# A change to a kernel

A Trainium2 kernel in Tile for eight cores. Each change is traced through the code before it is run; then its result is given, and at the end why.

## The inputs

From the reference program:

~~~python
D_MODEL = 1024
BATCH = 1
SEQ = 512
DEPTH = 1
ATT_PATTERNS = ((128, 1), (512, 4), (2048, 16))
ATT_GROUPS = len(ATT_PATTERNS)
ATT_HEADS = 8
ATT_HEAD_DIM = 64
ATT_WIDTH = ATT_HEADS * ATT_HEAD_DIM
ATT_BLOCK = 128
RWKV_WIDTH = D_MODEL
RWKV_HEAD_DIM = 64
RWKV_HEADS = RWKV_WIDTH // RWKV_HEAD_DIM
DECAY_LORA = 64
AAA_LORA = 64
GATE_LORA = 160
D_FF = 2816
CONV_WIDTH = 3
N_BRANCHES = 2
ATT_IN = ATT_GROUPS * 3 * ATT_WIDTH
RWKV_IN = 3 * RWKV_WIDTH + DECAY_LORA + AAA_LORA + GATE_LORA
GATE_IN = N_BRANCHES * D_MODEL
N_IN = ATT_IN + RWKV_IN + GATE_IN
RMS_EPS = 1e-6
GN_EPS = 64e-5
kernel_name = 'hybrid_dilated_attn_rwkv7_convffn_adaln'
_drawn_inputs = setup_float32
def setup_float32(seed: int = 0) -> dict:
    key = jax.random.key(0)
    ks = iter(jax.random.split(key, 32))
    f32 = jnp.float32
    L, D, C = DEPTH, D_MODEL, RWKV_WIDTH
    def nrm(shape, scale):
        return jax.random.normal(next(ks), shape, f32) * scale
    ramp = (jnp.arange(C, dtype=f32) / (C - 1)) ** 0.85
    inputs = {}
    inputs['x'] = nrm((BATCH, SEQ, D), 1.0)
    inputs['c'] = nrm((BATCH, D), 1.0)
    inputs['w_ada'] = nrm((L, D, 6 * D), 0.3 * D ** -0.5)
    inputs['b_ada'] = nrm((L, 6 * D), 0.02)
    inputs['norm1_w'] = 1.0 + nrm((L, D), 0.05)
    inputs['w_in'] = nrm((L, D, N_IN), D ** -0.5)
    inputs['b_gate'] = nrm((L, GATE_IN), 0.1)
    inputs['mu_shift'] = jax.random.uniform(next(ks), (L, RWKV_IN), f32)
    inputs['w0'] = -6.5 + 5.0 * ramp + nrm((L, C), 0.1)
    inputs['w2'] = nrm((L, DECAY_LORA, C), 0.1 * DECAY_LORA ** -0.5)
    inputs['a0'] = nrm((L, C), 0.1)
    inputs['a2'] = nrm((L, AAA_LORA, C), AAA_LORA ** -0.5)
    inputs['g2'] = nrm((L, GATE_LORA, C), GATE_LORA ** -0.5)
    inputs['k_k'] = 0.85 + nrm((L, C), 0.05)
    inputs['k_a'] = 1.0 + nrm((L, C), 0.05)
    inputs['r_k'] = nrm((L, RWKV_HEADS, RWKV_HEAD_DIM), 0.1)
    inputs['lnx_w'] = 1.0 + nrm((L, C), 0.05)
    inputs['lnx_b'] = nrm((L, C), 0.02)
    inputs['w_att_out'] = nrm((L, ATT_WIDTH, D), ATT_WIDTH ** -0.5)
    inputs['w_rwkv_out'] = nrm((L, C, D), C ** -0.5)
    inputs['w_o'] = nrm((L, D, D), D ** -0.5)
    inputs['norm2_w'] = 1.0 + nrm((L, D), 0.05)
    inputs['w_up'] = nrm((L, D, 2 * D_FF), D ** -0.5)
    inputs['conv_w'] = nrm((L, CONV_WIDTH, 2 * D_FF), CONV_WIDTH ** -0.5)
    inputs['conv_b'] = nrm((L, 2 * D_FF), 0.02)
    inputs['w_down'] = nrm((L, D_FF, D), D_FF ** -0.5)
    inputs['norm_f_w'] = 1.0 + nrm((D,), 0.05)
    return inputs
def setup_float32(seed=0):
    import zlib
    import numpy as np
    out = dict(_drawn_inputs(seed))
    spreads = {}
    factors = {'b_ada': 3.007,
     'norm1_w': 5.862,
     'b_gate': 8.0,
     'w2': 64.0,
     'a0': 8.0,
     'k_k': 200.0,
     'k_a': 7.638,
     'lnx_w': 200.0,
     'lnx_b': 200.0,
     'norm2_w': 29.544,
     'conv_b': 64.0,
     'w0': 6.216}
    for name, (base, spread) in spreads.items():
        noise = np.random.default_rng([zlib.crc32(name.encode()), seed]).standard_normal(out[name].shape)
        drawn = base * np.exp(spread * noise) if base else spread * noise
        out[name] = __import__('jax').numpy.asarray(drawn.astype(out[name].dtype))
    for name, factor in factors.items():
        out[name] = (out[name] * factor).astype(out[name].dtype)
    return out
def setup_inputs():
    return {k: jnp.asarray(v).astype(jnp.bfloat16) for k, v in setup_float32(0).items()}
~~~

## The kernel

This version passes the check below. Parts that the changes do not touch are left out, as marked.

~~~python
import concourse.bass as bass
from concourse import mybir
BF = mybir.dt.bfloat16
F32 = mybir.dt.float32
AF = mybir.ActivationFunctionType
ALU = mybir.AluOpType
AX = mybir.AxisListType
PSUM = bass.MemoryType.PSUM
GROUPS = [list(range(8))]
ALL = ("core_a", "core_b", "hbm")
ATT_IN = 4608
LOW = ATT_IN + 3072
GATE = LOW + 288
NEG = -1.0e9
def input_shard_spec():
    s = {n: (None, ALL) for n in ("w0", "a0", "k_k", "k_a", "lnx_w", "lnx_b", "b_gate")}
    s["r_k"] = (None, ALL, None)
    s["w2"] = (None, None, ALL)
    s["a2"] = (None, None, ALL)
    s["g2"] = (None, None, ALL)
    s["w_down"] = (None, ALL, None)
    return s
def kernel(tc, ins, outs):
    nc = tc.nc
    pid = nc.partition_id()
    out = outs[0]
    V, S, P, T = nc.vector, nc.scalar, nc.gpsimd, nc.tensor
    mm = T.matmul
    def bc(ap, axis, n):
        a = ap.unsqueeze(axis)
        shp = list(a.shape)
        shp[axis] = n
        return a.to_broadcast(shp)
    with tc.sbuf_pool(name="sb", bufs=1) as sb, tc.tile_pool(name="wk", bufs=2) as wk, \
            tc.tile_pool(name="psa", bufs=4, space=PSUM) as psa, \
            tc.tile_pool(name="psr", bufs=4, space=PSUM) as psr:
        def pA():
            return psa.tile([128, 512], F32, name="pa", tag="pa")
# ... lines 39 to 75 stand in the diff
            nc.sync.dma_start(out=t[:], in_=w_in[0, :, bass.ds(off, n)].rearrange("(k p) c -> p k c", p=128))
            return t
        wlo = wload("wlo", LOW, 288, 0)
        wk_ = wload("wkk", ATT_IN + 1024, 128, 128)
        wr_ = wload("wrr", ATT_IN, 128, 128)
        wv_ = wload("wvv", ATT_IN + 2048, 128, 128)
        wat = sb.tile([128, 8, 9, 64], BF, name="wat", tag="wat")
        for gs in (0, 1, 2, 3, 4, 5, 6, 7, 8):
            nc.sync.dma_start(out=wat[:, :, gs, :], in_=w_in[0, :, bass.ds(pid * 64 + gs * 512, 64)].rearrange("(k p) c -> p k c", p=128))
        wg_ = wload("wgt", GATE, 256, 256)
        wad2 = sb.tile([128, 8, 512], BF, name="wad2", tag="wad2")
# ... lines 87 to 110 stand in the diff
        P.memset(bones[64:128, 64:128], 1.0)
        ones = sb.tile([128, 128], BF, name="ones")
        P.memset(ones[:], 1.0)
        i64 = sb.tile([128, 64], BF, name="i64")
        V.tensor_tensor(i64[:], ident[:, 0:64], ident[:, 64:128], op=ALU.add)
        cmat = sb.tile([128, 128], BF, name="cmat")
        V.scalar_tensor_tensor(cmat[:], bones[:], -1.0 / 64, ident[:], ALU.mult, ALU.add)
        def sel(t, pat, base, cm, fill, op=ALU.is_ge):
            P.affine_select(out=t, in_=t, compare_op=op, fill=fill, base=base, pattern=pat, channel_multiplier=cm)
        mNU = sb.tile([128, 64], BF, name="mNU")
        mNL = sb.tile([128, 64], BF, name="mNL")
        mIU = sb.tile([128, 64], BF, name="mIU")
        P.memset(mNU[:], -1.0)
        P.memset(mNL[:], -1.0)
        P.memset(mIU[:], 1.0)
        for h in range(2):
            r = slice(64 * h, 64 * h + 64)
            sel(mNU[r], [[1, 64]], -1, -1, 0.0)
            sel(mNL[r], [[-1, 64]], -1, 1, 0.0)
            sel(mIU[r], [[1, 64]], 0, -1, 0.0)
        lvl = {}
        for b in (1, 2, 4, 8, 16, 32):
            n = 64 // b
            m2 = wk.tile([128, 128], BF, name="m2", tag="m2")
            P.memset(m2[:], 0.0)
            v = m2[:].rearrange("p (n r) -> p n r", r=2 * b)[:, :, 0:b]
            P.memset(v, 1.0)
# ... lines 138 to 140 left out
            P.tensor_tensor(m[:], m2[:, 0:64], m2[:, 64:128], op=ALU.add)
# ... lines 142 to 144 left out
        P.memset(m2[:], 0.0)
        v = m2[:].rearrange("p (n r) -> p n r", r=2)[:, :, 1:2]
        P.memset(v, 1.0)
        sel(v, [[-2, 64], [0, 1]], 0, 1, 0.0, ALU.is_equal)
        P.tensor_tensor(lv1t[:], m2[:, 0:64], m2[:, 64:128], op=ALU.add)
        mC = sb.tile([128, 128], BF, name="mC")
        mCt = sb.tile([128, 128], BF, name="mCt")
        mB = sb.tile([128, 128], BF, name="mB")
        mBt = sb.tile([128, 128], BF, name="mBt")
        for t in (mC, mCt):
            P.memset(t[:], 0.0)
        sel(mC[:], [[-1, 128]], 0, 1, NEG)
        sel(mCt[:], [[1, 128]], 0, -1, NEG)
        e4 = sb.tile([4, 128], BF, name="e4")
        P.memset(e4[:], 0.0)
        sel(e4[:].rearrange("p (n r) -> p n r", r=4), [[0, 32], [-1, 4]], 0, 1, 1.0, ALU.not_equal)
        pe4 = pA()
        mm(pe4[:, 0:128], e4[:], e4[:], start=True, stop=True)
        V.tensor_scalar(mB[:], pe4[:, 0:128], -NEG, NEG, op0=ALU.mult, op1=ALU.add)
        V.tensor_tensor(mBt[:], mB[:], mCt[:], op=ALU.min)
        V.tensor_tensor(mB[:], mB[:], mC[:], op=ALU.min)
# ... lines 166 to 185 stand in the diff
            return every
        ad1 = ada(wad1, 2, "ad1")
        ada1 = sb.tile([128, 16], F32, name="ada1")
# ... lines 189 to 195 stand in the diff
        for a in range(4):
            j = wk.tile([128, 1024], BF, name="junk", tag="junk")
            if a % 2 == 0:
# ... lines 199 to 240 stand in the diff
            V.scalar_tensor_tensor(z[0:M, 1:512], ps[0:M, 0:511], mu[0:M, i:i + 1], z[0:M, 1:512], ALU.mult, ALU.add)
            return z
        zwa = shifted(lambda k: wlo[:, k, 0:128], 128, 3, "zwa")
        zk = shifted(lambda k: wk_[:, k, :], 128, 1, "zk")
        zr = shifted(lambda k: wr_[:, k, :], 128, 0, "zr")
        zv = shifted(lambda k: wv_[:, k, :], 128, 2, "zv")
        S.activation(zwa[0:64, :], zwa[0:64, :], AF.Tanh)
        pw = pR()
        mm(pw[:], w2a2[0:64, :], zwa[0:64, :], start=True, stop=True)
        pa_ = pR()
        mm(pa_[:], w2a2[64:128, :], zwa[64:128, :], start=True, stop=True)
        thw = sb.tile([128, 512], F32, name="thw", tag="thw")
        S.activation(thw[:], pw[:], AF.Tanh, scale=0.5, bias=hw0[:, 0:1])
        tha = sb.tile([128, 512], BF, name="tha")
        S.activation(tha[:], pa_[:], AF.Tanh, scale=0.5, bias=hw0[:, 1:2])
        CD = -0.5 * 0.6065306597126334
# ... lines 257 to 274 stand in the diff
        emL = sb.tile([128, 512], BF, name="emL")
        S.activation(emL[:], L[:], AF.Exp, scale=-1.0)
        kmod = sb.tile([128, 512], BF, name="kmod")
# ... lines 278 to 291 stand in the diff
        V.tensor_tensor(rt[:], c8(zr), eL[:, :, 1:65], op=ALU.mult)
        HR = [slice(0, 64), slice(64, 128)]
        def pair(dst, lhs, rhs, cs=range(8), start=True, stop=True):
            for c in cs:
                for h in range(2):
                    r = HR[h]
                    mm(dst(r, c), lhs(r, c), rhs(r, c), start=start, stop=stop)
        def c3(ps):
            return ps[:].rearrange("p (a b) -> p a b", b=64)
        def g3(t):
            return lambda r, c: t[r, c, :]
        def masked(l, r, m, nm):
            ps = pR()
            p3 = c3(ps)
            pair(lambda q, c: p3[q, c, :], g3(l), g3(r))
            t = sb.tile([128, 8, 64], BF, name=nm)
            V.tensor_tensor(t[:], p3, bc(m[:], 1, 8), op=ALU.mult)
            return t
        N = masked(bt, at, mNU, "Nu")
        D = masked(at, bt, mNL, "Dl")
        aT = sb.tile([128, 8, 128], BF, name="aT")
# ... lines 313 to 315 left out
        zv3 = c8(zv)
        def transposed(srcs):
            ps = psr.tile([128, 2, 8, 64], BF, name="pr", tag="pr")
            for i, s in enumerate(srcs):
                for c in range(8):
                    for h in range(2):
                        r = HR[h]
                        T.transpose(ps[r, i, c, :], s[r, c, :], ident[r, r])
            return ps
        p1 = transposed((zv3, kt))
        S.activation(vT[:], p1[:, 0, :, :], AF.Copy)
        S.activation(kT[:], p1[:, 1, :, :], AF.Copy)
        AkT = masked(kt, at, mNU, "AkT")
        p2 = transposed((at, bt))
        S.activation(aT[:, :, 0:64], p2[:, 0, :, :], AF.Copy, scale=-1.0)
        S.activation(bT[:], p2[:, 1, :, :], AF.Copy)
        AbR = masked(bt, rt, mIU, "AbR")
        AkR = masked(kt, rt, mIU, "AkR")
        i64b = bc(i64[:], 1, 8)
        Tm = wk.tile([128, 8, 64], BF, name="Tm", tag="Tm")
        Qm = wk.tile([128, 8, 64], BF, name="Qm", tag="Qm")
        V.tensor_tensor(Tm[:], D[:], bc(lvl[1][:], 1, 8), op=ALU.mult)
        V.tensor_tensor(Tm[:], Tm[:], i64b, op=ALU.add)
        V.tensor_tensor(Qm[:], N[:], bc(lv1t[:], 1, 8), op=ALU.mult)
        V.tensor_tensor(Qm[:], Qm[:], i64b, op=ALU.add)
        for b in (2, 4, 8, 16, 32):
# ... lines 342 to 344 left out
            for hf in range(2):
                cs = range(4 * hf, 4 * hf + 4)
                cl = slice(4 * hf, 4 * hf + 4)
                px = pR()
                x3 = px[:, 0:256].rearrange("p (a b) -> p a b", b=64)
                pair(lambda r, c: x3[r, c - 4 * hf, :], g3(N), g3(Tm), cs)
                V.tensor_tensor(X[:, cl, :], x3, bc(lvl[b][:], 1, 4), op=ALU.mult)
                pq = pR()
                q3 = pq[:, 0:256].rearrange("p (a b) -> p a b", b=64)
                for c in cs:
                    for h in range(2):
                        r = HR[h]
                        mm(q3[r, c - 4 * hf, :], X[r, c, :], Qm[r, c, :], start=True, stop=False)
                        mm(q3[r, c - 4 * hf, :], ident[r, r], Qm[r, c, :], start=False, stop=True)
                S.activation(Qn[:, cl, :], q3, AF.Copy)
                if b < 32:
                    pt = pR()
                    t3 = pt[:, 0:256].rearrange("p (a b) -> p a b", b=64)
                    pair(lambda r, c: t3[r, c - 4 * hf, :], g3(Qm), g3(X), cs)
                    V.tensor_tensor(Tn[:, cl, :], t3, Tm[:, cl, :], op=ALU.add)
            Tm, Qm = Tn, Qn
        pz = pR()
        z3 = c3(pz)
        pair(lambda r, c: z3[r, c, :], g3(AkT), g3(vT))
        S.activation(aT[:, :, 64:128], z3, AF.Copy)
        UW = sb.tile([128, 8, 128], BF, name="UW", tag="UW")
        for hf in range(2):
            pu = pR()
            u3 = pu[:].rearrange("p (a b) -> p a b", b=128)
            cs = range(4 * hf, 4 * hf + 4)
            pair(lambda r, c: u3[r, c - 4 * hf, :], g3(Qm), g3(aT), cs)
            if hf == 0:
                S.activation(UW[:, 0:4, :], u3, AF.Copy)
# ... lines 378 to 381 left out
        pm = pR()
# ... lines 383 to 385 left out
        V.tensor_tensor(MT[:], m3, i64b, op=ALU.add)
        pg = pR()
        G3 = c3(pg)
        for c in range(7):
            for h in range(2):
                r = HR[h]
                mm(G3[r, c, :], bT[r, c, :], W(r, c), start=True, stop=False)
                mm(G3[r, c, :], kT[r, c, :], vT[r, c, :], start=False, stop=True)
        pr2 = pR()
# ... lines 395 to 397 left out
        V.tensor_tensor(RT[:], r3, rt[:], op=ALU.add)
        Sb = sb.tile([128, 8, 64], BF, name="Sb")
        GP = sb.tile([128, 7, 64], F32, name="GP")
        V.tensor_tensor(GP[:], G3[:, 0:7, :], eL[:, 0:7, 64:65].to_broadcast([128, 7, 64]), op=ALU.mult)
        V.tensor_copy(Sb[:, 1, :], GP[:, 0, :])
        pch = pR()
        C3 = c3(pch)
        for c in range(1, 7):
            for h in range(2):
                r = HR[h]
                mm(C3[r, c, :], MT[r, c, :], Sb[r, c, :], start=True, stop=True)
            V.scalar_tensor_tensor(Sb[:, c + 1, :], C3[:, c, :], eL[:, c, 64:65], GP[:, c, :], ALU.mult, ALU.add)
        py = pR()
        y3 = c3(py)
        for c in range(8):
            for h in range(2):
                r = HR[h]
                mm(y3[r, c, :], W(r, c), AbR[r, c, :], start=(c == 0), stop=False)
                mm(y3[r, c, :], vT[r, c, :], AkR[r, c, :], start=False, stop=False)
                if c > 0:
                    mm(y3[r, c, :], Sb[r, c, :], RT[r, c, :], start=False, stop=(c == 7))
        zg0 = shifted(lambda k: wlo[:, k, 128:256], 128, 4, "zg0")
        zg1 = shifted(lambda k: wlo[:, k, 256:288], 32, 5, "zg1")
        S.activation(zg0[:], zg0[:], AF.Tanh, scale=0.5)
        S.activation(zg1[0:32, :], zg1[0:32, :], AF.Tanh, scale=0.5)
        V.tensor_scalar(zg0[:], zg0[:], 0.5, 0.5, op0=ALU.mult, op1=ALU.add)
        V.tensor_scalar(zg1[0:32, :], zg1[0:32, :], 0.5, 0.5, op0=ALU.mult, op1=ALU.add)
        pgt = pA()
        mm(pgt[:], g2[:, 0, :], zg0[:], start=True, stop=False)
        mm(pgt[:], g2[0:32, 1, :], zg1[0:32, :], start=False, stop=True)
        gsb = sb.tile([128, 512], BF, name="gsb")
        S.activation(gsb[:], pgt[:], AF.Copy)
        rk = sb.tile([128, 512], BF, name="rk")
        V.scalar_tensor_tensor(rk[:], zr[:], pvf[:, 6:7], kmod[:], ALU.mult, ALU.mult)
        pb = pA()
        mm(pb[:], bones[:], rk[:], start=True, stop=True)
        bon = sb.tile([128, 512], BF, name="bon")
        V.tensor_tensor(bon[:], pb[:], zv[:], op=ALU.mult)
        V.tensor_scalar(bon[:], bon[:], pvf[:, 5:6], None, op0=ALU.add)
        V.tensor_tensor(bon[:], bon[:], gsb[:], op=ALU.mult)
        V.tensor_scalar(gsb[:], gsb[:], pvf[:, 4:5], None, op0=ALU.mult)
        ysb = sb.tile([128, 512], BF, name="ysb")
        S.activation(ysb[:], py[:], AF.Copy)
        pc = pR()
        mm(pc[:], cmat[:], ysb[:], start=True, stop=True)
        ysq = sb.tile([128, 512], BF, name="ysq")
        S.activation(ysq[:], pc[:], AF.Square)
        pvr = pR()
        mm(pvr[:], bones[:], ysq[:], start=True, stop=True)
        rst = sb.tile([128, 512], F32, name="rst", tag="rn")
        S.activation(rst[:], pvr[:], AF.Ln, scale=1.0 / 64, bias=gneps[:, 0:1])
        S.activation(rst[:], rst[:], AF.Exp, scale=-0.5)
        orw = sb.tile([128, 512], BF, name="orw")
# ... lines 451 to 481 stand in the diff
        for ti, tl in enumerate(tiles):
            ps = pA()
            for j, (g, i, kk) in enumerate(tl):
                o = ps[:, 128 * j:128 * j + 128]
                mm(o, gsl(qa[0:64, g, :], g, i), gsl(ka[0:64, g, :], g, kk), start=True, stop=False)
                mm(o, ident[:], (mCt if ti == 1 else mB if ti == 3 else mC)[:], start=False, stop=True)
            n = len(tl)
            V.tensor_reduce(mx[:, 4 * ti + 4 - n:4 * ti + 4], ps[:, 0:128 * n].rearrange("p (a b) -> p a b", b=128), axis=AX.X, op=ALU.max)
        V.tensor_tensor(mx[:, 1:4], mx[:, 1:4], mx[:, 5:8], op=ALU.max)
        prow = [pA() for _ in range(3)]
# ... lines 492 to 498 stand in the diff
        V.tensor_scalar(qa[64:65, :, :], bc(mrow[64:65, :], 1, 3), -1.0, None, op0=ALU.mult)
        po = pA()
        pT = []
        for ti, tl in enumerate(tiles):
            ps = pA()
            for j, (g, i, kk) in enumerate(tl):
                o = ps[:, 128 * j:128 * j + 128]
                mm(o, gsl(ka[:, g, :], g, kk), gsl(qa[:, g, :], g, i), start=True, stop=False)
                mm(o, ident[:], (mC if ti == 1 else mBt if ti == 3 else mCt)[:], start=False, stop=True)
            n = len(tl)
            p = sb.tile([128, 4, 128], BF, name=f"pT{ti}")
            S.activation(p[:, 0:n, :], ps[:, 0:128 * n].rearrange("p (a b) -> p a b", b=128), AF.Exp)
            for j, (g, i, kk) in enumerate(tl):
                mm(gsl(po[:], g, i), va[:, 4 * g + kk, :], p[:, j, :], start=(ti == 0 and j == 0), stop=(ti == 3 and j == 3))
        den = sb.tile([64, 512], F32, name="den", tag="mrow")
        S.activation(den[:], po[64:128, :], AF.Ln)
        S.activation(den[:], den[:], AF.Exp, scale=-1.0)
# ... lines 516 to 537 stand in the diff
            wo.append(sb.tile([128, 2, 1024], BF, name=f"wo{q}", tag=("wad1", "wgt", "wlo", "wo3")[q]))
            nc.sync.dma_start(out=wo[q][:], in_=ins["w_o"][0, 256 * q:256 * q + 256, :].rearrange("(k p) c -> p k c", p=128))
        wup = sb.tile([128, 8, 2, 352], BF, name="wup", tag="wat")
        for hf in range(2):
            nc.sync.dma_start(out=wup[:, :, hf, :], in_=ins["w_up"][0, :, bass.ds(pid * 352 + hf * 2816, 352)].rearrange("(k p) c -> p k c", p=128))
# ... lines 543 to 548 stand in the diff
            T.transpose(pt[:, k, :], xo[:, 128 * k:128 * k + 128], ident[0:64, 0:64])
        V.tensor_copy(xoT[:], pt[:])
        orr = sb.tile([128, 8, 64], BF, name="orr")
        a2a(orr[:], orw[:].rearrange("p (s f) -> p s f", s=8), "R p S f -> S p R f")
        gflat = gtr[:].rearrange("p r t f -> p (r t) f")
        pya = pA()
        ya3 = c3(pya)
        for d in range(8):
            for k in range(8):
                mm(ya3[:, d, :], wao[:, k, 128 * d:128 * d + 128], oar[:, k, :], start=(k == 0), stop=(k == 7))
        za = sb.tile([128, 8, 64], BF, name="za", tag="at")
        V.scalar_tensor_tensor(za[:], gflat[:, 0:8, :], 1.0, ya3, ALU.add, ALU.mult)
        pyr = pR()
        yr3 = c3(pyr)
        for d in range(8):
            for k in range(8):
                mm(yr3[:, d, :], wro[:, k, 128 * d:128 * d + 128], orr[:, k, :], start=(k == 0), stop=(k == 7))
        zz = sb.tile([128, 8, 64], BF, name="zz", tag="bt")
        V.scalar_tensor_tensor(zz[:], gflat[:, 8:16, :], 1.0, yr3, ALU.add, ALU.mult)
        V.tensor_tensor(zz[:], zz[:], za[:], op=ALU.add)
        pw2 = pR()
        w3 = c3(pw2)
        for d in range(8):
# ... lines 572 to 589 stand in the diff
        h2a = sb.tile([128, 8, 8, 64], BF, name="h2a", tag="xt")
        with tc.collective(replica_groups=GROUPS, shared_outs=[h2a[:]], sems=1) as cc:
            (rs,) = cc.sems
            inc = cc.remote_dma_broadcast_einops(h2a[:], h2[:], remote_sem=rs, repeat="R p k f -> S p R k f")
            cc.wait_inc(rs, inc, acquire=[h2a[:]])
        x2h = sb.tile([128, 8, 64], BF, name="x2h", tag="rt")
        x2l = sb.tile([128, 8, 64], BF, name="x2l", tag="kn")
        P.tensor_copy(x2h[:], x2[:])
        P.tensor_tensor(x2l[:], x2[:], x2h[:], op=ALU.subtract)
        pf = [pR(), pR()]
        for d in range(8):
# ... lines 601 to 608 stand in the diff
            M = MS[m]
            u = []
            for hf in range(2):
                ps = pA()
# ... lines 613 to 627 stand in the diff
            fs = fsb[:, hf]
            fr = frb[:, hf]
            for d4 in range(4):
                d = 4 * hf + d4
                ps = pA()
                for m in range(3):
                    mm(ps[:], wdn[0:MS[m], m, 128 * d:128 * d + 128], act[0:MS[m], m, :], start=(m == 0), stop=(m == 2))
                src = ps[:].rearrange("p (s f) -> p s f", s=8)
                if d % 2 == 0:
                    S.activation(fs[:, :, d4, :], src, AF.Identity, scale=gt2[:, d:d + 1])
                else:
                    V.tensor_scalar(fs[:, :, d4, :], src, gt2[:, d:d + 1], None, op0=ALU.mult)
            a2a(fr, fs, "R p S d f -> S p R d f")
            for d4 in range(4):
                o = pf[hf][0:64, 128 * d4:128 * d4 + 128]
                for r in range(8):
                    mm(o, fr[:, r, d4, :], ident[:], start=False, stop=(r == 7 and d4 == 3))
        sf = sb.tile([64, 4], F32, name="sf")
        for hf in range(2):
            j = wk.tile([64, 512], BF, name="junkf", tag="junkf")
            S.activation(j[:], pf[hf][0:64, :], AF.Square, accum_out=sf[:, hf:hf + 1])
        P.tensor_tensor(sf[:, 2:3], sf[:, 0:1], sf[:, 1:2], op=ALU.add)
        P.tensor_scalar(sf[:, 2:3], sf[:, 2:3], 1.0 / 1024, 1e-6, op0=ALU.mult, op1=ALU.add)
        P.tensor_tensor(sf[:, 3:4], sf[:, 2:3], mhalf[0:64, 0:1], op=ALU.pow)
# ... lines 652 to 660 stand in the diff
~~~

## The check

Each version is built for the chip and then run in the instruction-level simulator with its race detector on. The run must end, and the outputs must be finite and agree with the reference within bounds. A version can fail by a data race, a semaphore race, a deadlock, NaN or inf, wrong values, a read of memory that it has not written, or a refusal by the build. The simulator fills memory that was never written with NaN and refuses most reads of bytes that still belong to an earlier tile. Tile gives a tile its slot at its first write; tiles of one tag take their slots in the order in which the code first writes them, while other ready work may be reordered; a deadlock over slots is found when the kernel is built.

## Change 1, to the kernel above

~~~diff
--- before.py
+++ after.py
@@ -39,37 +39,33 @@
         def pR():
             return psr.tile([128, 512], F32, name="pr", tag="pr")
         w_in = ins["w_in"]
-        crow = sb.tile([128, 8], BF, name="crow")
-        nc.sync.dma_start(out=crow[:], in_=ins["c"][0].rearrange("(t p) -> p t", p=128))
+        rowA = sb.tile([72, 128], BF, name="rowA")
+        nc.sync.dma_start(out=rowA[0:8, :], in_=ins["c"][0].rearrange("(t p) -> t p", p=128))
         wad1 = sb.tile([128, 8, 256], BF, name="wad1", tag="wad1")
         nc.sync.dma_start(out=wad1[:], in_=ins["w_ada"][0, :, bass.ds(pid * 256, 256)].rearrange("(k p) c -> p k c", p=128))
+        nc.sync.dma_start(out=rowA[8:16, :], in_=ins["norm1_w"][0].rearrange("(t p) -> t p", p=128))
+        nc.sync.dma_start(out=rowA[16:24, :], in_=ins["norm2_w"][0].rearrange("(t p) -> t p", p=128))
+        nc.sync.dma_start(out=rowA[24:72, :], in_=ins["b_ada"][0].rearrange("(t p) -> t p", p=128))
         xt = sb.tile([128, 4, 1024], BF, name="xt", tag="xt")
         xr = ins["x"][0].rearrange("(a p) d -> a p d", p=128)
         for a in range(4):
             nc.scalar.dma_start(out=xt[:, a, :], in_=xr[a])
-        def vec(name, ap, shape):
-            t = sb.tile(shape, BF, name=name)
-            nc.gpsimd.dma_start(out=t[:], in_=ap)
-            return t
-        n1w = vec("n1w", ins["norm1_w"][0].rearrange("(t p) -> p t", p=128), [128, 8])
-        bada = vec("bada", ins["b_ada"][0].rearrange("(t p) -> p t", p=128), [128, 48])
+        rowB = sb.tile([15, 128], BF, name="rowB")
+        V.memset(rowB[:], 0.0)
         mu_s = ins["mu_shift"][0]
-        mu3 = vec("mu3", mu_s[0:3072].rearrange("(t q) -> q t", t=3)[bass.ds(pid * 128, 128), :], [128, 3])
-        mul = sb.tile([128, 3], BF, name="mul")
-        P.memset(mul[:], 0.0)
-        nc.gpsimd.dma_start(out=mul[:, 0:2], in_=mu_s[3072:3328].rearrange("(t p) -> p t", p=128))
-        nc.gpsimd.dma_start(out=mul[0:32, 2:3], in_=mu_s[3328:3360].rearrange("(t p) -> p t", p=32))
-        pv = sb.tile([128, 8], BF, name="pv")
+        nc.scalar.dma_start(out=rowB[9:12, :], in_=mu_s[0:3072].rearrange("(t q) -> t q", t=3)[:, bass.ds(pid * 128, 128)])
+        nc.scalar.dma_start(out=rowB[12:14, :], in_=mu_s[3072:3328].rearrange("(t p) -> t p", p=128))
+        nc.scalar.dma_start(out=rowB[14:15, 0:32], in_=mu_s[3328:3360].rearrange("(t p) -> t p", p=32))
         for i, n in enumerate(("w0", "a0", "k_k", "k_a", "lnx_w", "lnx_b")):
-            nc.gpsimd.dma_start(out=pv[:, i:i + 1], in_=ins[n][0].rearrange("(t p) -> p t", p=128))
-        nc.gpsimd.dma_start(out=pv[:, 6:7], in_=ins["r_k"][0].rearrange("h e -> (h e)").rearrange("(t p) -> p t", p=128))
-        bg = vec("bg", ins["b_gate"][0].rearrange("(t p) -> p t", p=128), [128, 2])
+            nc.scalar.dma_start(out=rowB[i:i + 1, :], in_=ins[n][0].rearrange("(t p) -> t p", p=128))
+        nc.scalar.dma_start(out=rowB[6:7, :], in_=ins["r_k"][0].rearrange("h e -> (h e)").rearrange("(t p) -> t p", p=128))
+        nc.scalar.dma_start(out=rowB[7:9, :], in_=ins["b_gate"][0].rearrange("(t p) -> t p", p=128))
         w2a2 = sb.tile([128, 128], BF, name="w2a2")
-        nc.gpsimd.dma_start(out=w2a2[0:64, :], in_=ins["w2"][0])
-        nc.gpsimd.dma_start(out=w2a2[64:128, :], in_=ins["a2"][0])
+        nc.scalar.dma_start(out=w2a2[0:64, :], in_=ins["w2"][0])
+        nc.scalar.dma_start(out=w2a2[64:128, :], in_=ins["a2"][0])
         g2 = sb.tile([128, 2, 128], BF, name="g2")
-        nc.gpsimd.dma_start(out=g2[:, 0, :], in_=ins["g2"][0, 0:128, :])
-        nc.gpsimd.dma_start(out=g2[0:32, 1, :], in_=ins["g2"][0, 128:160, :])
+        nc.scalar.dma_start(out=g2[:, 0, :], in_=ins["g2"][0, 0:128, :])
+        nc.scalar.dma_start(out=g2[0:32, 1, :], in_=ins["g2"][0, 128:160, :])
         def wload(name, col, n, dyn):
             t = sb.tile([128, 8, n], BF, name=name, tag=name)
             off = (pid * dyn + col) if dyn else col
@@ -87,24 +83,23 @@
         nc.sync.dma_start(out=wad2[:], in_=ins["w_ada"][0, :, bass.ds(pid * 512 + 2048, 512)].rearrange("(k p) c -> p k c", p=128))
         xo = sb.tile([64, 1024], BF, name="xo")
         nc.sync.dma_start(out=xo[:], in_=ins["x"][0, bass.ds(pid * 64, 64), :])
-        n2w = vec("n2w", ins["norm2_w"][0].rearrange("(t p) -> p t", p=128), [128, 8])
         wao = sb.tile([64, 8, 1024], BF, name="wao", tag="wao")
         nc.sync.dma_start(out=wao[:], in_=ins["w_att_out"][0].rearrange("(k p) c -> p k c", p=64))
         wro = sb.tile([128, 8, 1024], BF, name="wro")
         for q in range(4):
             nc.sync.dma_start(out=wro[:, 2 * q:2 * q + 2, :], in_=ins["w_rwkv_out"][0, 256 * q:256 * q + 256, :].rearrange("(k p) c -> p k c", p=128))
-        cvb = sb.tile([128, 2, 3, 4], BF, name="cvb")
-        P.memset(cvb[:], 0.0)
-        for hf in range(2):
-            for j in range(4):
-                src = ins["conv_w"][0, j] if j < 3 else ins["conv_b"][0]
-                nc.gpsimd.dma_start(out=cvb[:, hf, 0:2, j], in_=src[bass.ds(pid * 352 + hf * 2816, 256)].rearrange("(t p) -> p t", p=128))
-                nc.gpsimd.dma_start(out=cvb[0:96, hf, 2:3, j], in_=src[bass.ds(pid * 352 + hf * 2816 + 256, 96)].rearrange("(t p) -> p t", p=96))
-        nfb = sb.tile([64, 1024], BF, name="nfb")
-        nc.gpsimd.dma_start(out=nfb[:], in_=ins["norm_f_w"][:].partition_broadcast(64))
         ident = sb.tile([128, 128], BF, name="ident")
         P.memset(ident[:], 0.0)
         P.affine_select(out=ident[:], in_=ident[:], compare_op=ALU.not_equal, fill=1.0, base=0, pattern=[[-1, 128]], channel_multiplier=1)
+        mhalf = sb.tile([128, 4], F32, name="mhalf")
+        P.memset(mhalf[:], -0.5)
+        gneps = sb.tile([128, 3], F32, name="gneps")
+        P.memset(gneps[:, 0:1], 64e-5)
+        P.memset(gneps[:, 1:2], 1e-6)
+        P.memset(gneps[:, 2:3], 1e-30)
+        pw_ = psa.tile([128, 512], F32, name="pa", tag="pa")
+        for i in range(50):
+            mm(pw_[:, 0:128], ident[:], ident[:], start=True, stop=True)
         bones = sb.tile([128, 128], BF, name="bones")
         P.memset(bones[:], 0.0)
         P.memset(bones[0:64, 0:64], 1.0)
@@ -166,20 +161,24 @@
         scm = sb.tile([128, 8, 64], BF, name="scm")
         P.memset(scm[:], 1.0)
         P.memset(scm[:, :, 0:1], 0.0)
-        mhalf = sb.tile([128, 4], F32, name="mhalf")
-        P.memset(mhalf[:], -0.5)
-        gneps = sb.tile([128, 2], F32, name="gneps")
-        P.memset(gneps[:, 0:1], 64e-5)
-        P.memset(gneps[:, 1:2], 1e-6)
-        def ada(wt, n, nm):
-            ps = pA()
+        ptA = psr.tile([128, 72], BF, name="pr", tag="pr")
+        T.transpose(ptA[:], rowA[:], ident[0:72, 0:72])
+        colA = sb.tile([128, 72], F32, name="colA")
+        V.tensor_copy(colA[:], ptA[:])
+        crow = sb.tile([128, 8], BF, name="crow")
+        V.tensor_copy(crow[:], ptA[:, 0:8])
+        n1w = colA[:, 8:16]
+        n2w = colA[:, 16:24]
+        bada = colA[:, 24:72]
+        def ada(wt, n, nm, stream=None):
+            ps = pR()
             for t in range(n):
                 for k in range(8):
                     mm(ps[:, t:t + 1], wt[:, k, 128 * t:128 * t + 128], crow[:, k:k + 1], start=(k == 0), stop=(k == 7))
             mine = sb.tile([128, n], F32, name=nm + "m")
             V.tensor_copy(mine[:], ps[:, 0:n])
             every = sb.tile([128, 8, n], F32, name=nm + "e")
-            with tc.collective(replica_groups=GROUPS, shared_outs=[every[:]], sems=1) as cc:
+            with tc.collective(replica_groups=GROUPS, shared_outs=[every[:]], sems=1, stream=stream) as cc:
                 (rs,) = cc.sems
                 inc = cc.remote_dma_broadcast_einops(every[:], mine[:], remote_sem=rs, repeat="R p f -> S p R f")
                 cc.wait_inc(rs, inc, acquire=[every[:]])
@@ -189,7 +188,7 @@
         V.tensor_tensor(ada1[:], ad1[:].rearrange("p r f -> p (r f)"), bada[:, 0:16], op=ALU.add)
         sh1 = ada1[:, 0:8]
         s1 = sb.tile([128, 8], F32, name="s1")
-        V.scalar_tensor_tensor(s1[:], ada1[:, 8:16], 1.0, n1w[:], ALU.add, ALU.mult)
+        V.scalar_tensor_tensor(s1[:], ada1[:, 8:16], 1.0, n1w, ALU.add, ALU.mult)
         ss = sb.tile([128, 4], F32, name="ss")
         rs1 = sb.tile([128, 4], F32, name="rs1")
         xn = sb.tile([128, 4, 1024], BF, name="xn", tag="xn")
@@ -199,42 +198,42 @@
                 S.activation(j[:], xt[:, a, :], AF.Square, accum_out=ss[:, a:a + 1])
             else:
                 V.scalar_tensor_tensor(j[:], xt[:, a, :], 1.0, xt[:, a, :], ALU.mult, ALU.mult, accum_out=ss[:, a:a + 1])
-        for a2 in range(2):
-            c2 = slice(2 * a2, 2 * a2 + 2)
-            P.tensor_scalar(ss[:, c2], ss[:, c2], 1.0 / 1024, 1e-6, op0=ALU.mult, op1=ALU.add)
-            P.tensor_tensor(rs1[:, c2], ss[:, c2], mhalf[:, 0:2], op=ALU.pow)
+        for a in range(4):
+            c1 = slice(a, a + 1)
+            P.tensor_scalar(ss[:, c1], ss[:, c1], 1.0 / 1024, 1e-6, op0=ALU.mult, op1=ALU.add)
+            P.tensor_tensor(rs1[:, c1], ss[:, c1], mhalf[:, 0:1], op=ALU.pow)
+        hT = sb.tile([128, 8, 512], BF, name="hT", tag="hT")
+        pts = [psa.tile([128, 2, 512], BF, name="pa", tag="pa") for _ in range(4)]
         for a in range(4):
             V.tensor_scalar(xn[:, a, :], xt[:, a, :], rs1[:, a:a + 1], None, op0=ALU.mult)
-        hT = sb.tile([128, 8, 512], BF, name="hT", tag="hT")
-        for k2 in range(4):
-            pt = psa.tile([128, 2, 512], BF, name="pa", tag="pa")
-            for k in range(2):
-                for a in range(4):
-                    T.transpose(pt[:, k, 128 * a:128 * a + 128], xn[:, a, 256 * k2 + 128 * k:256 * k2 + 128 * k + 128], ident[:])
-            for k in range(2):
-                kk = 2 * k2 + k
-                if k == 0:
-                    S.activation(hT[:, kk, :], pt[:, k, :], AF.Identity, scale=s1[:, kk:kk + 1], bias=sh1[:, kk:kk + 1])
-                else:
-                    V.tensor_scalar(hT[:, kk, :], pt[:, k, :], s1[:, kk:kk + 1], sh1[:, kk:kk + 1], op0=ALU.mult, op1=ALU.add)
-        mu = sb.tile([128, 6], F32, name="mu")
+            for kk in range(8):
+                T.transpose(pts[kk // 2][:, kk % 2, 128 * a:128 * a + 128], xn[:, a, 128 * kk:128 * kk + 128], ident[:])
+        for kk in range(8):
+            src = pts[kk // 2][:, kk % 2, :]
+            if kk in (1, 3, 6):
+                S.activation(hT[:, kk, :], src, AF.Identity, scale=s1[:, kk:kk + 1], bias=sh1[:, kk:kk + 1])
+            else:
+                V.tensor_scalar(hT[:, kk, :], src, s1[:, kk:kk + 1], sh1[:, kk:kk + 1], op0=ALU.mult, op1=ALU.add)
+        ptB = psr.tile([128, 16], BF, name="pr", tag="pr")
+        T.transpose(ptB[:, 0:15], rowB[:], ident[0:15, 0:15])
+        colB = sb.tile([128, 16], F32, name="colB")
+        V.tensor_copy(colB[:, 0:15], ptB[:, 0:15])
+        mu = colB[:, 9:15]
         omu = sb.tile([128, 6], F32, name="omu")
-        V.tensor_copy(mu[:, 0:3], mu3[:])
-        V.tensor_copy(mu[:, 3:6], mul[:])
-        V.tensor_scalar(omu[:], mu[:], -1.0, 1.0, op0=ALU.mult, op1=ALU.add)
-        pvf = sb.tile([128, 8], F32, name="pvf")
-        V.tensor_copy(pvf[:, 0:7], pv[:, 0:7])
-        hw0 = sb.tile([128, 4], F32, name="hw0")
+        V.tensor_scalar(omu[:], mu, -1.0, 1.0, op0=ALU.mult, op1=ALU.add)
+        pvf = colB
+        hw0 = sb.tile([128, 5], F32, name="hw0")
         V.tensor_scalar(hw0[:, 0:2], pvf[:, 0:2], 0.5, None, op0=ALU.mult)
         V.tensor_scalar(hw0[:, 2:3], pvf[:, 3:4], 0.5, None, op0=ALU.mult)
         V.tensor_scalar(hw0[:, 3:4], pvf[:, 3:4], -0.5, 1.0, op0=ALU.mult, op1=ALU.add)
+        V.tensor_scalar(hw0[:, 4:5], pvf[:, 2:3], 0.5, None, op0=ALU.mult)
         hbg = sb.tile([128, 2], F32, name="hbg")
-        V.tensor_scalar(hbg[:], bg[:], 0.5, None, op0=ALU.mult)
+        V.tensor_scalar(hbg[:], colB[:, 7:9], 0.5, None, op0=ALU.mult)
         def proj(ps, w, M):
             for k in range(8):
                 mm(ps[0:M, :], w(k), hT[:, k, :], start=(k == 0), stop=(k == 7))
         def shifted(w, M, i, nm):
-            ps = pA()
+            ps = (pA if i > 3 else pR)()
             proj(ps, w, M)
             z = sb.tile([128, 512], BF, name=nm)
             S.activation(z[0:M, :], ps[0:M, :], AF.Identity, scale=omu[0:M, i:i + 1])
@@ -257,18 +256,15 @@
         V.tensor_scalar(thw[:], thw[:], CD, CD, op0=ALU.mult, op1=ALU.add)
         L = sb.tile([128, 512], F32, name="L", tag="L")
         V.tensor_tensor_scan(L[:], scm[:].rearrange("p a b -> p (a b)"), thw[:], 0.0, ALU.mult, ALU.add)
-        kkr = sb.tile([128, 512], BF, name="kkr")
-        V.tensor_scalar(kkr[:], zk[:], pvf[:, 2:3], None, op0=ALU.mult)
         sq = sb.tile([128, 512], BF, name="sq")
-        V.tensor_tensor(sq[:], kkr[:], kkr[:], op=ALU.mult)
+        S.activation(sq[:], zk[:], AF.Square, scale=pvf[:, 2:3])
         pn = pR()
         mm(pn[:], bones[:], sq[:], start=True, stop=True)
         rn = sb.tile([128, 512], F32, name="rn", tag="rn")
-        V.tensor_scalar(rn[:], pn[:], 1e-24, None, op0=ALU.max)
-        S.activation(rn[:], rn[:], AF.Ln)
+        S.activation(rn[:], pn[:], AF.Ln, bias=gneps[:, 2:3])
         S.activation(rn[:], rn[:], AF.Exp, scale=-0.5)
         kn = sb.tile([128, 512], BF, name="kn", tag="kn")
-        V.tensor_tensor(kn[:], kkr[:], rn[:], op=ALU.mult)
+        V.scalar_tensor_tensor(kn[:], rn[:], 1.0e12, zk[:], ALU.min, ALU.mult)
         eL = sb.tile([128, 8, 65], F32, name="eL")
         P.memset(eL[:, :, 0:1], 1.0)
         S.activation(eL[:, :, 1:65], L[:].rearrange("p (a b) -> p a b", a=8), AF.Exp)
@@ -278,14 +274,34 @@
         V.tensor_scalar(kmod[:], tha[:], hw0[:, 2:3], hw0[:, 3:4], op0=ALU.mult, op1=ALU.add)
         V.tensor_tensor(kmod[:], kmod[:], zk[:], op=ALU.mult)
         asg = sb.tile([128, 512], BF, name="asg")
-        V.tensor_scalar(asg[:], tha[:], 0.5, 0.5, op0=ALU.mult, op1=ALU.add)
+        V.tensor_scalar(asg[:], tha[:], hw0[:, 4:5], hw0[:, 4:5], op0=ALU.mult, op1=ALU.add)
+        qa = sb.tile([65, 3, 512], BF, name="qa")
+        ka = sb.tile([65, 3, 512], BF, name="ka")
+        P.memset(ka[64:65, :, :], 1.0)
+        for g in range(3):
+            ps = pA()
+            proj(ps, lambda k: wat[:, k, 3 * g:3 * g + 2, :], 128)
+            S.activation(qa[0:64, g, :], ps[0:64, :], AF.Copy, scale=0.125)
+            V.tensor_copy(ka[0:64, g, :], ps[64:128, :])
+        va = sb.tile([128, 12, 128], BF, name="va", tag="va")
+        P.memset(va[:, :, 64:128], 1.0)
+        def gsl(ap2, g, i):
+            if g == 0:
+                return ap2[:, 128 * i:128 * i + 128]
+            return ap2.rearrange("p (a r) -> p r a", r=4)[:, i, :]
+        for q in range(3):
+            ps = pA()
+            for i in range(4):
+                for k in range(8):
+                    mm(ps[:, 64 * i:64 * i + 64], gsl(hT[:, k, :], q, i), wat[:, k, 3 * q + 2, :], start=(k == 0), stop=(k == 7))
+            V.tensor_copy(va[:, 4 * q:4 * q + 4, 0:64], ps[:, 0:256].rearrange("p (a b) -> p a b", b=64))
         def c8(t):
             return t[:].rearrange("p (a b) -> p a b", a=8)
         at = sb.tile([128, 8, 64], BF, name="at", tag="at")
         bt = sb.tile([128, 8, 64], BF, name="bt", tag="bt")
         kt = sb.tile([128, 8, 64], BF, name="kt", tag="kt")
         rt = sb.tile([128, 8, 64], BF, name="rt", tag="rt")
-        V.tensor_tensor(at[:], c8(kn), eL[:, :, 0:64], op=ALU.mult)
+        V.scalar_tensor_tensor(at[:], c8(kn), pvf[:, 2:3], eL[:, :, 0:64], ALU.mult, ALU.mult)
         V.tensor_tensor(asg[:], asg[:], kn[:], op=ALU.mult)
         V.tensor_tensor(bt[:], c8(asg), c8(emL), op=ALU.mult)
         V.tensor_tensor(kt[:], c8(kmod), c8(emL), op=ALU.mult)
@@ -451,31 +467,11 @@
         V.tensor_tensor(orw[:], pc[:], rst[:], op=ALU.mult)
         V.tensor_tensor(orw[:], orw[:], gsb[:], op=ALU.mult)
         V.tensor_tensor(orw[:], orw[:], bon[:], op=ALU.add)
-        def a2a(dst, src, pat):
-            with tc.collective(replica_groups=GROUPS, shared_outs=[dst], sems=1) as cc:
+        def a2a(dst, src, pat, stream=None):
+            with tc.collective(replica_groups=GROUPS, shared_outs=[dst], sems=1, stream=stream) as cc:
                 (rs,) = cc.sems
                 inc = cc.remote_dma_broadcast_einops(dst, src, remote_sem=rs, rearrange=pat)
                 cc.wait_inc(rs, inc, acquire=[dst])
-        qa = sb.tile([65, 3, 512], BF, name="qa")
-        ka = sb.tile([65, 3, 512], BF, name="ka")
-        P.memset(ka[64:65, :, :], 1.0)
-        for g in range(3):
-            ps = pA()
-            proj(ps, lambda k: wat[:, k, 3 * g:3 * g + 2, :], 128)
-            S.activation(qa[0:64, g, :], ps[0:64, :], AF.Copy, scale=0.125)
-            V.tensor_copy(ka[0:64, g, :], ps[64:128, :])
-        va = sb.tile([128, 12, 128], BF, name="va", tag="va")
-        P.memset(va[:, :, 64:128], 1.0)
-        def gsl(ap2, g, i):
-            if g == 0:
-                return ap2[:, 128 * i:128 * i + 128]
-            return ap2.rearrange("p (a r) -> p r a", r=4)[:, i, :]
-        for q in range(3):
-            ps = pA()
-            for i in range(4):
-                for k in range(8):
-                    mm(ps[:, 64 * i:64 * i + 64], gsl(hT[:, k, :], q, i), wat[:, k, 3 * q + 2, :], start=(k == 0), stop=(k == 7))
-            V.tensor_copy(va[:, 4 * q:4 * q + 4, 0:64], ps[:, 0:256].rearrange("p (a b) -> p a b", b=64))
         tiles = [[(0, i, i) for i in range(4)], [(0, i, i - 1) for i in range(1, 4)],
                  [(1, i, i) for i in range(4)], [(2, i, i) for i in range(4)]]
         mx = sb.tile([128, 16], BF, name="mx")
@@ -492,7 +488,7 @@
         for g, c0 in ((0, 0), (1, 8), (2, 12)):
             for i in range(4):
                 mm(gsl(prow[g][0:1, :], g, i), mx[:, c0 + i:c0 + i + 1], ident[:], start=True, stop=True)
-        mrow = sb.tile([65, 512], F32, name="mrow", tag="mrow")
+        mrow = sb.tile([65, 512], BF, name="mrow")
         V.tensor_copy(mrow[64:65, :], prow[0][0:1, :])
         V.tensor_tensor(mrow[64:65, :], prow[1][0:1, :], mrow[64:65, :], op=ALU.max)
         V.tensor_tensor(mrow[64:65, :], prow[2][0:1, :], mrow[64:65, :], op=ALU.max)
@@ -516,22 +512,22 @@
         oat = sb.tile([64, 512], BF, name="oat")
         V.tensor_tensor(oat[:], po[0:64, :], den[:], op=ALU.mult)
         oar = sb.tile([64, 8, 64], BF, name="oar")
-        a2a(oar[:], oat[:].rearrange("p (s f) -> p s f", s=8), "R p S f -> S p R f")
+        a2a(oar[:], oat[:].rearrange("p (s f) -> p s f", s=8), "R p S f -> S p R f", "side")
         gts = sb.tile([128, 8, 2, 64], BF, name="gts")
         gtr = sb.tile([128, 8, 2, 64], BF, name="gtr")
         for t in range(2):
             ps = pA()
             proj(ps, lambda k: wg_[:, k, 128 * t:128 * t + 128], 128)
             S.activation(gts[:, :, t, :], ps[:].rearrange("p (s f) -> p s f", s=8), AF.Tanh, scale=0.5, bias=hbg[:, t:t + 1])
-        a2a(gtr[:], gts[:], "R p S t f -> S p R t f")
-        ad2 = ada(wad2, 4, "ad2")
+        a2a(gtr[:], gts[:], "R p S t f -> S p R t f", "side")
+        ad2 = ada(wad2, 4, "ad2", "side")
         ada2 = sb.tile([128, 32], F32, name="ada2")
         V.tensor_tensor(ada2[:], ad2[:].rearrange("p r f -> p (r f)"), bada[:, 16:48], op=ALU.add)
         gt1h = sb.tile([128, 8], F32, name="gt1h")
         V.tensor_scalar(gt1h[:], ada2[:, 0:8], 0.5, None, op0=ALU.mult)
         sh2 = ada2[:, 8:16]
         s2 = sb.tile([128, 8], F32, name="s2")
-        V.scalar_tensor_tensor(s2[:], ada2[:, 16:24], 1.0, n2w[:], ALU.add, ALU.mult)
+        V.scalar_tensor_tensor(s2[:], ada2[:, 16:24], 1.0, n2w, ALU.add, ALU.mult)
         gt2 = ada2[:, 24:32]
         wo = []
         for q in range(4):
@@ -543,6 +539,17 @@
         wdn = sb.tile([128, 3, 1024], BF, name="wdn", tag="xn")
         nc.sync.dma_start(out=wdn[:, 0:2, :], in_=ins["w_down"][0, 0:256, :].rearrange("(k p) c -> p k c", p=128))
         nc.sync.dma_start(out=wdn[0:96, 2, :], in_=ins["w_down"][0, 256:352, :])
+        rowC = sb.tile([24, 128], BF, name="rowC")
+        V.memset(rowC[:], 0.0)
+        for hf in range(2):
+            o = pid * 352 + hf * 2816
+            b = 12 * hf
+            nc.sync.dma_start(out=rowC[b:b + 6, :].rearrange("(j t) p -> j t p", t=2), in_=ins["conv_w"][0][:, bass.ds(o, 256)].rearrange("j (t p) -> j t p", p=128))
+            nc.sync.dma_start(out=rowC[b + 6:b + 8, :], in_=ins["conv_b"][0][bass.ds(o, 256)].rearrange("(t p) -> t p", p=128))
+            nc.sync.dma_start(out=rowC[b + 8:b + 11, 0:96], in_=ins["conv_w"][0][:, bass.ds(o + 256, 96)])
+            nc.sync.dma_start(out=rowC[b + 11:b + 12, 0:96], in_=ins["conv_b"][0][bass.ds(o + 256, 96)].rearrange("(t p) -> t p", p=96))
+        nfb = sb.tile([64, 1024], BF, name="nfb")
+        nc.sync.dma_start(out=nfb[:], in_=ins["norm_f_w"][:].partition_broadcast(64))
         xoT = sb.tile([128, 8, 64], F32, name="xoT")
         pt = psa.tile([128, 8, 64], BF, name="pa", tag="pa")
         for k in range(8):
@@ -572,18 +579,18 @@
             for k in range(8):
                 mm(w3[:, d, :], wo[k // 2][:, k % 2, 128 * d:128 * d + 128], zz[:, k, :], start=(k == 0), stop=(k == 7))
         x2 = sb.tile([128, 8, 64], F32, name="x2", tag="thw")
-        V.tensor_tensor(x2[:], w3, bc(gt1h[:], 2, 64), op=ALU.mult)
-        V.tensor_tensor(x2[:], x2[:], xoT[:], op=ALU.add)
         x2s = sb.tile([128, 8, 64], BF, name="x2s", tag="kt")
-        S.activation(x2s[:], x2[:], AF.Square)
+        xs = sb.tile([128, 8, 64], F32, name="xs", tag="L")
+        for d in range(8):
+            V.scalar_tensor_tensor(x2[:, d, :], w3[:, d, :], gt1h[:, d:d + 1], xoT[:, d, :], ALU.mult, ALU.add)
+            S.activation(x2s[:, d, :], x2[:, d, :], AF.Square)
+            P.tensor_scalar(xs[:, d, :], x2[:, d, :], s2[:, d:d + 1], None, op0=ALU.mult)
         pn2 = pR()
         for k in range(8):
             mm(pn2[:, 0:64], ones[:], x2s[:, k, :], start=(k == 0), stop=(k == 7))
         r2 = sb.tile([128, 64], F32, name="r2")
         S.activation(r2[:], pn2[:, 0:64], AF.Ln, scale=1.0 / 1024, bias=gneps[:, 1:2])
         S.activation(r2[:], r2[:], AF.Exp, scale=-0.5)
-        xs = sb.tile([128, 8, 64], F32, name="xs", tag="L")
-        V.tensor_tensor(xs[:], x2[:], bc(s2[:], 2, 64), op=ALU.mult)
         V.tensor_tensor(xs[:], xs[:], bc(r2[:], 1, 8), op=ALU.mult)
         h2 = sb.tile([128, 8, 64], BF, name="h2")
         V.tensor_tensor(h2[:], xs[:], bc(sh2, 2, 64), op=ALU.add)
@@ -601,8 +608,12 @@
             o = pf[d // 4][0:64, 128 * (d % 4):128 * (d % 4) + 128]
             mm(o, x2h[:, d, :], ident[:], start=(d % 4 == 0), stop=False)
             mm(o, x2l[:, d, :], ident[:], start=False, stop=False)
-        cv = sb.tile([128, 2, 3, 4], F32, name="cv")
-        V.tensor_copy(cv[:], cvb[:])
+        ptC = psr.tile([128, 24], BF, name="pr", tag="pr")
+        T.transpose(ptC[:], rowC[:], ident[0:24, 0:24])
+        cv = sb.tile([128, 24], F32, name="cv")
+        V.tensor_copy(cv[:], ptC[:])
+        def cvp(hf, m, j):
+            return 12 * hf + (8 + j if m == 2 else 6 + m if j == 3 else 2 * j + m)
         MS = [128, 128, 96]
         act = sb.tile([128, 3, 512], BF, name="act", tag="va")
         for m in range(3):
@@ -613,15 +624,16 @@
                 for k in range(8):
                     mm(ps[0:M, :].rearrange("p (r f) -> p r f", r=8), wup[:, k, hf, 128 * m:128 * m + M], h2a[:, :, k, :], start=(k == 0), stop=(k == 7))
                 cf = wk.tile([128, 512], F32, name=f"cf{hf}", tag=f"cf{hf}")
-                w_ = lambda j: cv[0:M, hf, m, j:j + 1]
+                w_ = lambda j: cv[0:M, cvp(hf, m, j):cvp(hf, m, j) + 1]
                 S.activation(cf[0:M, :], ps[0:M, :], AF.Identity, scale=w_(2), bias=w_(3))
                 V.scalar_tensor_tensor(cf[0:M, 1:512], ps[0:M, 0:511], w_(1), cf[0:M, 1:512], ALU.mult, ALU.add)
                 V.scalar_tensor_tensor(cf[0:M, 2:512], ps[0:M, 0:510], w_(0), cf[0:M, 2:512], ALU.mult, ALU.add)
                 u.append(cf)
             th = wk.tile([128, 512], F32, name="th", tag="th")
             S.activation(th[0:M, :], u[0][0:M, :], AF.Tanh, scale=0.5)
-            V.scalar_tensor_tensor(th[0:M, :], th[0:M, :], 1.0, u[0][0:M, :], ALU.add, ALU.mult)
-            V.scalar_tensor_tensor(act[0:M, m, :], th[0:M, :], 0.5, u[1][0:M, :], ALU.mult, ALU.mult)
+            P.tensor_scalar(th[0:M, :], th[0:M, :], 0.5, 0.5, op0=ALU.mult, op1=ALU.add)
+            P.tensor_tensor(th[0:M, :], th[0:M, :], u[0][0:M, :], op=ALU.mult)
+            V.tensor_tensor(act[0:M, m, :], th[0:M, :], u[1][0:M, :], op=ALU.mult)
         fsb = sb.tile([128, 2, 8, 4, 64], BF, name="fsb", tag="wad2")
         frb = sb.tile([128, 2, 8, 4, 64], BF, name="frb", tag="hT")
         for hf in range(2):
@@ -652,9 +664,11 @@
         fo = sb.tile([64, 1024], BF, name="fo", tag="UW")
         for hf in range(2):
             V.scalar_tensor_tensor(fo[:, 512 * hf:512 * hf + 512], pf[hf][0:64, :], sf[:, 3:4], nfb[:, 512 * hf:512 * hf + 512], ALU.mult, ALU.mult)
-        fa = sb.tile([64, 8, 1024], BF, name="fa", tag="wao")
-        with tc.collective(replica_groups=GROUPS, shared_outs=[fa[:]], sems=1) as cc:
-            (rs,) = cc.sems
-            inc = cc.remote_dma_broadcast_einops(fa[:], fo[:], remote_sem=rs, repeat="R p f -> S p R f")
-            cc.wait_inc(rs, inc, acquire=[fa[:]])
-        nc.sync.dma_start(out=out[0].rearrange("(r p) d -> p r d", p=64), in_=fa[:])
+        fa = sb.tile([64, 2, 8, 512], BF, name="fa", tag="wao")
+        with tc.collective(replica_groups=GROUPS, shared_outs=[fa[:]], sems=2) as cc:
+            for hf in range(2):
+                inc = cc.remote_dma_broadcast_einops(fa[:, hf], fo[:, 512 * hf:512 * hf + 512], remote_sem=cc.sems[hf], repeat="R p f -> S p R f")
+            for hf in range(2):
+                cc.wait_inc(cc.sems[hf], inc, acquire=[fa[:, hf]])
+        for hf in range(2):
+            nc.sync.dma_start(out=out[0].rearrange("(r p) d -> p r d", p=64)[:, :, 512 * hf:512 * hf + 512], in_=fa[:, hf])
~~~

### Trace

1. Hunks in order.
 - Loads: `rowA` [72,128], `rowB` [15,128] replace column loads; small loads move to sync and scalar queues.
 - Constants: `mhalf`, `gneps` (third column 1e-30) move up; 50 matmuls into `pw_` (tag "pa"); `cvb`, `nfb`, `n2w` loads go.
 - `ptA` (tag "pr"), `colA`, `crow`; `ada` uses `pR()` and takes `stream`.
 - `s1` operand; one-column rms; `pts` (four "pa" banks); `ptB`/`colB`; `hw0` gains column 4; `shifted` uses `pR` for i<=3.
 - k_k is factored out of `kn`; `qa`/`ka`/`va` move up.
 - `a2a` gets `stream`; `mrow` becomes BF without the tag; three collectives go to "side".
 - `rowC` [24,128] and `nfb` on sync; x2 loop per d; `ptC`/`cv`/`cvp`; gating on P; `fa` in halves with two semaphores.

2. `rowA`: rows 0:8 c, 8:16 norm1, 16:24 norm2, 24:72 b_ada (6144/128 = 48). All 72 rows are written before `T.transpose(ptA[:], rowA[:], ident[0:72, 0:72])`, so no unwritten byte meets the identity. The output is [128,72] bf16 in a bank, an even unit-step run, which is the form the Trainium skill's PSUM page says lands in place. Column t holds elements 128t+p, as the old "(t p) -> p t" did. `bada[:, 0:16]` and `bada[:, 16:48]` fit its 48 columns. Closed.

3. `rowB`: a memset fills 15 rows, then DMAs fill rows 0..5, 6, 7:9, 9:12, 12:14, and 32 elements of row 14. `mu = colB[:, 9:15]` gives i=0..2 r,k,v, i=3,4 the two 128-wide low parts, i=5 the last 32. `pvf = colB` keeps indices 0..6. `hbg` takes 7:9, two values of the sharded b_gate (256 per core).
 Does the odd count of 15 damage anything? The same page says an odd count zeroes the half-word after the last element. That is column 15 of `ptB`, which is 16 wide, and only `ptB[:, 0:15]` is read. Closed.

4. PSUM slots, "pa", four of them. `pw_` is written 50 times and never read; its last accessor is the last matmul, on PE, and nothing later needs its data. `pe4` is released after the mB write. Then `pts[0..3]` need all four: a=0 writes kk 0..7 into all four, a=3 ends them. Is another "pa" tile needed before they are read? Their readers need `s1`, `sh1`, thus `ad1`, and `ada` now draws from `pR`. No cycle. Each pts tile is 2*512*2 = 2048 bytes, one bank, and transposes accumulate nothing. V reads kk=0 and S kk=1 of one bank; Tile serialises same-bank accesses by two engines.

5. "pr", four slots: ptA, ad1's ps, ptB, zwa, zk, zr, zv, pw, pa_, pn. Each is released by copies that need no later "pr" tile. `omu` needs only ptB, written before zwa. Later, `ad2`'s ps comes after `pvr`, before `pyr`; its matmuls need `wad2` and `crow` only. `pf` holds two slots to the end, and `ptC` is a third. No cycle.

6. k_k arithmetic. `sq` = (zk*k_k)^2; `rn` = (sum+1e-30)^-0.5, clamped at 1e12, as 1e-24 did before. `kn` = rn*zk lacks k_k. `at` multiplies by `pvf[:, 2:3]`; `asg` = tha*0.5k_k+0.5k_k = k_k*sigmoid, so asg*kn restores it for `bt`. Does another printed line read `kn`? Only `x2l` by tag. The two pointer scalars of `asg` are both F32. Ln's argument is at least 1e-30. Closed.

7. Rms: `P.tensor_tensor(rs1[:, c1], ss[:, c1], mhalf[:, 0:1], op=ALU.pow)` takes SBUF only; `mhalf` is memset earlier. Each xn row block waits for its own column. Closed.

8. Moved attention block: hT is complete and wat loaded; `gsl` is defined before its uses. Its six "pa" tiles are short-lived. The later zg0, zg1, pgt, pb follow. `va`'s tag is next taken by `act`, after the last `po` matmul.
 `mrow` in BF: prow holds bf16 `mx` values multiplied by a 0/1 identity, so the maxima are exactly representable. `den` keeps tag "mrow"; whether or not the default tag equals it, `mrow`'s last read precedes `den`'s first write. Closed.

9. Streams: oar, gtr, ad2 go to "side"; each collective opens its own `cc.sems` and acquires its own destination, all three un-tagged buffers. How the builder orders two streams is not printed; no printed line lets a wait count another's increment.

10. `rowC`. For hf=0, b=0; for hf=1, b=12. Rows b..b+5 hold conv_w (j,t), b+6..7 conv_b, b+8..10 the tails, b+11 the bias tail. `cvp`: hf=0,m=0,j=0 gives 0; m=1,j=2 gives 5; m=1,j=3 gives 7; hf=1,m=2,j=3 gives 23. These match. The offsets reach 7*352+2816+256+96 = 5632, the exact width. The memset zeroes columns 96:128 of tail rows.
 The destination `rowC[b:b+6, :].rearrange("(j t) p -> j t p", t=2)` raises a question: does it step partitions in a non-leading dim? As written it is j: 2 rows x 3, t: 1 row x 2, p: 1 x 128. The Trainium skill's DMA page warns that such an SBUF side mis-addresses, since only dim 0 names the partition. Taken literally, odd rows would keep the memset zeros. Yet 2 rows x 3 over 1 row x 2 is exactly one row x 6, a single partition dim; unlike the page's "(k p) f -> p k f", order is kept and the two dims fold. Whether the lowering folds them is not in the printed lines. This stays the open risk; the address set itself is rows b..b+5, inside the tile.

11. x2 loop: V reads one PSUM input `w3[:, d, :]`, a pointer scalar and SBUF `xoT`; S squares it; P scales by `s2[:, d:d+1]`, with no PSUM operand on P. Tags thw, kt and L have their last readers (emL, eL, transposes) far earlier. `pn2` reads all eight slices after. Values are as before, with s2 applied first.

12. Gating: 0.5*tanh+0.5, times u0 on P, times u1 on V, equals the old 0.5*(th+1)*u0*u1. The P operands are wk tiles in SBUF, of two buffers each. Closed.

13. `fa`: [64,2,8,512] is 16 KiB per partition, as before. Each half has its own semaphore; both transfers are the same `repeat` broadcast, so reusing `inc` from hf=1 for both waits is consistent. `fo` is written fully before. The output DMA of each half follows its acquire and covers columns 512*hf onward. Closed.

14. Space: gone are kkr (1024 B) and the small columns; added are rows of 256 B, colA 288 B and possibly 1 KiB for mrow. Growth is negligible.

15. Weighing: slots, arithmetic and indices all close. The riskiest new access is the split-partition destination in step 10. Its dims fold to six consecutive rows in order, which is the line in favour; if they are not folded, the result would be wrong convolution weights. The two streams are a smaller unknown. The forecast is a pass, with wrong values as the main alternative.

Verdict before the run: it passes the check (chance of passing: 70 in 100).

### Result

The version read memory that it had not written, or went out of bounds.

~~~text
concourse.bass_interp.WorkerFailure: Worker process crashed during simulation: 1 (exit code 1), 2 (exit code 1), 3 (exit code 1), 4 (exit code 1), 5 (exit code 1), 6 (exit code 1), 7 (exit code 1), 8 (exit code 1)
Worker 1 raised ValueError: rowC_1674: access pattern [[256, 3], [1, 256]] at element offset 0, with 2-byte elements, spans bytes [0, 512) of each partition, counted from the tensor's first byte there, but the tensor's bytes there are [0, 256). On trn2 a run past the end does not wrap into the next partition: it lands on whatever is allocated after the tensor in the same one. Keep the access inside the tensor, or allocate one tensor that covers the whole range
(The other workers' errors are in this exception's `raised`, and on stderr.)
~~~

## Trying a fix

Step 10 found this fault. In the message on `rowC`, `[256, 3]` is j stepping two rows; t and p folded into `[1, 256]`, so 512 bytes run past the 256-byte row. A repair must keep the row pair in dim 0: one DMA per tap, shaped like the `conv_b` load.

~~~diff
--- before.py
+++ after.py
@@ -545,5 +545,6 @@
             o = pid * 352 + hf * 2816
             b = 12 * hf
-            nc.sync.dma_start(out=rowC[b:b + 6, :].rearrange("(j t) p -> j t p", t=2), in_=ins["conv_w"][0][:, bass.ds(o, 256)].rearrange("j (t p) -> j t p", p=128))
+            for j in range(3):
+                nc.sync.dma_start(out=rowC[b + 2 * j:b + 2 * j + 2, :], in_=ins["conv_w"][0, j][bass.ds(o, 256)].rearrange("(t p) -> t p", p=128))
             nc.sync.dma_start(out=rowC[b + 6:b + 8, :], in_=ins["conv_b"][0][bass.ds(o, 256)].rearrange("(t p) -> t p", p=128))
             nc.sync.dma_start(out=rowC[b + 8:b + 11, 0:96], in_=ins["conv_w"][0][:, bass.ds(o + 256, 96)])
~~~

Each tap now fills rows `b + 2 * j` and `b + 2 * j + 1` through a plain two-row destination, the form already used for `rowB[12:14, :]`, and `cvp` still finds every value at `2 * j + m`. Four more DMAs on the sync queue are the only addition, and no tile grows. The crash may have hidden a fault later in the run, the "side" streams or the halved `fa` broadcast being the likeliest, so some doubt stays. Chance of passing: 83 in 100.

The patched version passed the check.

The pass confirms the cause and cures the fault; the patched version was not run on a chip. The price is three tap transfers per half instead of one. "must keep the row pair in dim 0" is too strict: one row per DMA would do. "every value at `2 * j + m`" is false: that index, plus `12 * hf`, serves taps with m below 2; tails use `8 + j`, biases `6 + m` or 11.

## Why change 1 failed

The Trainium skill's DMA page gives the rule: an SBUF-side pattern takes its partitions from dim 0, and later steps stay in that partition's row. The old loads into `cvb[:, hf, 0:2, j]` obeyed it, with t a step inside the row.

On a chip the t=1 blocks would land after the tensor, and the odd rows of the six would keep the memset zeros (not run).

The trace in hindsight. Step 10 quoted the right line and the right warning, worked out that odd rows would keep zeros, then set this aside because "order is kept and the two dims fold". The fold assumed was j with t into six rows. No printed line does that: the rearrange fixes j as dim 0 and t as a later dim, and the rule goes by dim 0 alone. Preserved element order is no exemption. The check needed only the printed shapes: a step of 128 elements in a row of 128 leaves the tensor.

Step 10's "Rows b..b+5 hold conv_w (j,t)" and "the address set itself is rows b..b+5, inside the tile" are therefore false for the failing version; the patched version makes them true. Step 15 repeats the fold and names wrong values as the alternative, where the run stopped at the access itself.

Step 11 misnames two last readers: on the printed lines `kt` is last read for `AkR = masked(kt, rt, mIU, "AkR")`, after the transposes, and `thw` by the scan that writes `L`. Both still come well before the x2 loop, so its conclusion holds.

To carry over. In any SBUF-side DMA pattern, one that splits the partition axis by rearrange included, take only dim 0 as partitions, and check that the remaining dims' span fits in the tensor's bytes per partition, even if a split keeps the rows in order.
